# A change to a kernel

A Trainium2 kernel in raw Bass. Each change is traced through the code before it is run; then its result is given, and at the end why.

## The inputs

From the reference program:

~~~python
D_MODEL = 1024
BATCH = 1
SEQ = 1024
DEPTH = 2
CHUNK = 64
HEAD_DIM = 64
A_Q_HEADS = 8
A_KV_HEADS = 2
A_WINDOW = 128
A_WINDOW_CHUNKS = A_WINDOW // CHUNK
B_HEADS = 8
SB_BLOCK = 128
C_HEADS = 16
C_LEFT_CHUNKS = 8
C_REL_CLIP = 256
C_REL_SIZE = (CHUNK - 1) + C_REL_CLIP + 1
T5_BUCKETS = 32
T5_MAX_DIST = 128
N_GROUPS = 4
EXPERTS_PER_GROUP = 8
N_EXPERTS = N_GROUPS * EXPERTS_PER_GROUP
D_EXPERT = 512
MOE_TOP_K = 2
MOE_BLOCK = 128
DEEPNORM_ALPHA = (2 * DEPTH) ** 0.25
DEEPNORM_BETA = (8 * DEPTH) ** -0.25
LN_EPS = 1e-5
NEG_INF = -1e30
N_EVEN = (DEPTH + 1) // 2
N_ODD = DEPTH // 2
A_Q_W = A_Q_HEADS * HEAD_DIM
A_KV_W = A_KV_HEADS * HEAD_DIM
B_W = B_HEADS * HEAD_DIM
AB_SPLIT_SIZES = (A_Q_W, A_KV_W, A_KV_W, B_W, B_W, B_W)
AB_IN = sum(AB_SPLIT_SIZES)
AB_OUT = A_Q_W + B_W
C_W = C_HEADS * HEAD_DIM
kernel_name = "hybrid_swa_stickbreak_chunkattn_hmoe"
_drawn_inputs = setup_inputs
def setup_inputs(seed: int = 0) -> dict:
    key = jax.random.key(seed)
    ks = jax.random.split(key, 18)
    f32 = jnp.float32
    nrm = lambda k, shape, sc: jax.random.normal(k, shape, f32) * sc
    return {
        "x": nrm(ks[0], (BATCH, SEQ, D_MODEL), 1.0),
        "ab_w_in": nrm(ks[1], (N_EVEN, D_MODEL, AB_IN), D_MODEL ** -0.5),
        "ab_w_out": nrm(ks[2], (N_EVEN, AB_OUT, D_MODEL), AB_OUT ** -0.5 * DEEPNORM_BETA),
        "ab_sinks": nrm(ks[3], (N_EVEN, A_Q_HEADS), 0.5),
        "t5_bias": nrm(ks[4], (T5_BUCKETS, A_Q_HEADS), 0.5),
        "c_w_in": nrm(ks[5], (N_ODD, D_MODEL, 3 * C_W), D_MODEL ** -0.5),
        "c_w_out": nrm(ks[6], (N_ODD, C_W, D_MODEL), C_W ** -0.5 * DEEPNORM_BETA),
        "c_rel_bias": nrm(ks[7], (N_ODD, C_HEADS, C_REL_SIZE), 0.5),
        "ln_gain": 1.0 + nrm(ks[8], (DEPTH, 2, D_MODEL), 0.02),
        "ln_bias": nrm(ks[9], (DEPTH, 2, D_MODEL), 0.02),
        "moe_w_group": nrm(ks[10], (DEPTH, D_MODEL, N_GROUPS), D_MODEL ** -0.5),
        "moe_b_group": nrm(ks[11], (DEPTH, N_GROUPS), 0.01),
        "moe_w_router": nrm(ks[12], (DEPTH, N_GROUPS, D_MODEL, EXPERTS_PER_GROUP), D_MODEL ** -0.5),
        "moe_b_router": nrm(ks[13], (DEPTH, N_GROUPS, EXPERTS_PER_GROUP), 0.01),
        "moe_w_gate": nrm(ks[14], (DEPTH, N_EXPERTS, D_MODEL, D_EXPERT), D_MODEL ** -0.5),
        "moe_w_up": nrm(ks[15], (DEPTH, N_EXPERTS, D_MODEL, D_EXPERT), D_MODEL ** -0.5),
        "moe_w_down": nrm(ks[16], (DEPTH, N_EXPERTS, D_EXPERT, D_MODEL), D_EXPERT ** -0.5 * DEEPNORM_BETA),
    }
def setup_inputs(seed=0):
    import zlib
    import numpy as np
    out = dict(_drawn_inputs(seed))
    spreads = {}
    factors = {'ab_sinks': 25.416,
     'c_rel_bias': 2.957,
     'moe_b_group': 17.033,
     'moe_b_router': 7.258,
     't5_bias': 2.956}
    for name, (base, spread) in spreads.items():
        noise = np.random.default_rng([zlib.crc32(name.encode()), seed]).standard_normal(out[name].shape)
        drawn = base * np.exp(spread * noise) if base else spread * noise
        out[name] = jnp.asarray(drawn.astype(out[name].dtype))
    for name, factor in factors.items():
        out[name] = (out[name] * factor).astype(out[name].dtype)
    return out
~~~

## The kernel

This version passes the check below. Parts that the changes do not touch are left out, as marked.

~~~python
import math
from contextlib import ExitStack
import numpy as np
import concourse.bass as bass
import concourse.mybir as mybir
F32 = mybir.dt.float32
F32R = mybir.dt.float32r
BF16 = mybir.dt.bfloat16
I32 = mybir.dt.int32
ALU = mybir.AluOpType
ACT = mybir.ActivationFunctionType
AX = mybir.AxisListType
P = 128
SEQ = 1024
D = 1024
TILES = SEQ // P
CH = D // P
DH = 64
BANK = 512
CHUNK = 64
ALPHA = 4 ** 0.25
LN_EPS = 1e-5
NEG = -1e30
GROUPS, PER_GROUP = 4, 8
EXPERTS = GROUPS * PER_GROUP
FF = 512
FCH = FF // P
PAIRS = 2 * SEQ
EXTRA = PAIRS // P - 1
BLOCKS = EXPERTS + EXTRA
NO_ROW = 4 * PAIRS
LINE_A, LINE_C = 384, 768
SLOT_W = 4096
KB = 256
AT_X_HI, AT_X_LO, AT_ROWS, AT_WORK = 0, 32, 64, 96
# ... lines 36 to 69 left out
        self.index = {(j.m, j.pair.n): i for i, j in enumerate(self.jobs)}
# ... lines 71 to 132 left out
    def __init__(self, eng, sem, base=0):
        self.eng, self.sem, self.base, self.n = eng, sem, base, 0
    def link(self, ins):
        self.n += 1
        ins.then_inc(self.sem, 1)
        self.eng.wait_ge(self.sem, self.base + self.n)
def build(nc, x, ab_w_in, ab_w_out, ab_sinks, t5_bias, c_w_in, c_w_out, c_rel_bias, ln_gain, ln_bias,
          moe_w_group, moe_b_group, moe_w_router, moe_b_router, moe_w_gate, moe_w_up, moe_w_down, out):
    ctx = ExitStack()
    with ctx:
# ... lines 143 to 147 left out
        lines_a_dram = nc.dram_tensor("bias_lines_a", [8, LINE_A], F32)
# ... lines 149 to 152 left out
        ident = sb("ident", [P, P])
        psum = ctx.enter_context(nc.psum_tensor("psum", [P, 8 * BANK], F32))
        def bank(b, n=1):
            return psum[:, b * BANK:(b + n) * BANK]
# ... lines 157 to 159 left out
        w_pair = sb("w_pair", [P, 2, TILES])
        slot_rows = sb("slot_rows", [P, BLOCKS, 2], I32)
        plan = sb("plan", [P, EXTRA + 2], I32)
        stats = sb("stats", [P, 4, 20])
# ... lines 164 to 172 left out
        def place(kb, elements, dt=F32):
            names[0] += 1
            assert kb * 1024 + elements * (2 if dt == BF16 else 4) <= ARENA_KB * 1024
            return nc.alloc_sbuf_tensor_at(f"arena_{names[0]}", [P, elements], dt, offset=arena0 + int(kb * 1024))[:]
# ... lines 177 to 189 left out
        def sems(*names):
            made = [nc.alloc_semaphore(n) for n in names]
            phase_sems.extend(made)
            return made
# ... lines 194 to 286 left out
                    def keep_tile(t):
                        for g in (2 * t, 2 * t + 1):
                            act.wait_ge(turned, g + 1)
                            split_hi(act, cols_of(x_hi, g % 2, g // 2), by_chunk(g % 4)).then_inc(hi_kept, 1)
# ... lines 291 to 310 left out
                    def keep_tile(t):
                        for g in (2 * t, 2 * t + 1):
                            dve.wait_ge(hi_kept, g + 1)
                            split_lo(dve, cols_of(x_lo, g % 2, g // 2), by_chunk(g % 4),
                                     cols_of(x_hi, g % 2, g // 2)).then_inc(lo_kept, 1)
# ... lines 316 to 337 left out
                def tensor(pe, project):
                    def turn_tile(t):
                        pe.wait_ge(x_in[t], 16)
                        for g in (2 * t, 2 * t + 1):
                            if g >= 4:
                                pe.wait_ge(lo_kept, g - 3)
                            transpose_group(pe, bank(g % 4), rows_all[:, g // 2, :], 4 * (g % 2), 4, CH
                                            ).then_inc(turned, 1)
                    def first_halves(i):
                        for part in range(2):
                            project(i, 0, part)
                    pe.wait_ge(ident_ready, 2)
                    for t in range(5):
                        turn_tile(t)
                    first_halves(0)
                    turn_tile(5)
                    first_halves(1)
                    turn_tile(6)
                    first_halves(2)
                    turn_tile(7)
                    pe.wait_ge(lo_kept, 2 * TILES)
                self.half_ready = lambda pe: pe.wait_ge(lo_kept, TILES)
                self.sync, self.gpsimd, self.scalar, self.vector, self.tensor = sync, gpsimd, scalar, vector, tensor
        def attention(layer, lead):
# ... lines 362 to 417 left out
            B_TURN, B_PROJ, B_OUT = 4, 6, 7
# ... lines 419 to 440 left out
            def _(sp):
                def fetch_bias(n):
                    pair = plan.pairs[n]
                    if n == 0:
                        sp.wait_ge(lines_a_out if pair.kind == "a" else lines_c_out, 16)
                    for h in range(2):
                        need(sp, s_read[h], TILES * (n - 1))
                    for h in range(2):
                        head = pair.p + 4 * h if pair.kind == "a" else 2 * pair.p + h
                        rows = (bias_rows(lines_a_dram, LINE_A, head, width) if pair.kind == "a" else
                                bias_rows(lines_c_dram, LINE_C, head, width))
                        sp.dma_start(bias[n % 2][h], rows).then_inc(bias_in[n % 2], 16)
                lead.sync(sp)
                fetch_bias(0)
                for n in range(len(plan.pairs)):
                    for at, i in enumerate(plan.fills[n]):
                        sp.wait_ge(lo_ready, i if plan.slot[i - 1] == plan.slot[i] else 1)
                        fetch_job(sp, layer, i)
                        if at == 0 and n + 1 < n_soft:
                            fetch_bias(n + 1)
                sp.wait_ge(proj_done, 2 * len(plan.jobs))
                for c in range(4):
                    fetch_out(sp, layer, c)
            @block.tensor
            def _(pe):
                def project(i, g, part):
                    steps = ((w_hi[w_slot(i)], x_hi), (w_hi[w_slot(i)], x_lo), (w_lo[w_slot(i)], x_hi))
                    for a in range(12 * part, 12 * part + 12):
# ... lines 469 to 477 left out
                        mm = pe.matmul(job_bank(i, g), w[:, c * P:(c + 1) * P], xs[:, c, half_cols(g)],
# ... lines 479 to 499 left out
                def turn(s, h, what):
# ... lines 501 to 505 left out
                    for b in range(4 * g, min(pair.blocks[t], 4 * g + 4)):
                        mm = pe.transpose(bank(B_TURN + h)[:, (b - 4 * g) * P:(b - 4 * g + 1) * P],
                                          probs_of(s, h)[:, b * P:(b + 1) * P], ident[:])
                    mm.then_inc(t_ready[h], 1)
                def turn_values(s, h):
# ... lines 511 to 513 left out
                    for j in range(4):
                        mm = pe.transpose(bank(B_TURN + h)[:, j * P:(j + 1) * P],
                                          v_t[:, (4 * h + j) * P:(4 * h + j + 1) * P], ident[:])
                    mm.then_inc(t_ready[h], 1)
                def apply(s):
# ... lines 519 to 524 left out
                    for b in range(pair.blocks[t]):
                        for h in range(2):
                            mm = pe.matmul(bank(B_OUT)[DH * h:DH * (h + 1), (t % 4) * P:(t % 4 + 1) * P],
# ... lines 528 to 530 left out
                    mm.then_inc(o_ready, 1)
# ... lines 532 to 555 left out
            def keep_turned(eng, copy, s, h, what):
                pair, t = plan.at(s)
                a, b = (0, min(pair.blocks[t], 4) * P) if what == "low" else (BANK, pair.blocks[t] * P)
                eng.wait_ge(t_ready[h], plan.group[s][what] + 1)
                need(eng, o_ready, s - 1)
                copy(probs_t[s % 2][h][:, a:b], bank(B_TURN + h)[:, 0:b - a]).then_inc(t_copied[h], 1)
            def free_for(eng, i):
# ... lines 563 to 567 left out
                elif job.m == K and plan.before(n) is not None:
                    for h in range(2):
                        eng.wait_ge(s_ready[h], TILES * (plan.before(n) + 1))
            @block.scalar
            def _(act):
# ... lines 573 to 577 left out
                def keep_half(i, g):
# ... lines 579 to 584 left out
                    if job.m == Q:
                        act.mul(q_hi[b][:, cols], job_bank(i, g), DH ** -0.5).then_inc(hi_kept, 1)
                    elif job.m == K:
                        act.copy(k_hi[kv][:, cols], job_bank(i, g)).then_inc(hi_kept, 1)
                    if g == 1 and plan.first <= i + 2 < len(plan.jobs):
                        split_w(i + 2)
                def keep_values(s, h):
                    pair, _ = plan.at(s)
                    act.wait_ge(t_ready[h], plan.group[s]["values"] + 1)
                    if plan.before(pair.n) is not None:
                        act.wait_ge(o_ready, TILES * (plan.before(pair.n) + 1))
                    act.copy(v_r[pair.kv][:, half_cols(h)], bank(B_TURN + h)).then_inc(t_copied[h], 1)
                def soft(s, h):
# ... lines 598 to 602 left out
                    act.activation(probs_a[s % 2][h][:, 0:ahead + nk], biased[h][:, 0:ahead + nk], ACT.Exp,
                                   bias=low[s % 2][h], scale=-1.0, accum_out=rowsum[s % 2][h]
# ... lines 605 to 640 left out
            def _(dve):
                chain = Chain(dve, dve_seq)
# ... lines 643 to 645 left out
                def keep_half(i, g):
# ... lines 647 to 651 left out
                    else:
                        dve.wait_ge(hi_kept, plan.nth_split[i, g] + 1)
# ... lines 654 to 659 left out
                    else:
                        old = [n for m, n in plan.index if m == V and n < job.pair.n]
                        if old:
                            for h in range(2):
                                dve.wait_ge(t_ready[h], plan.group[TILES * max(old)]["values"] + 1)
# ... lines 665 to 685 left out
                def scale(s):
                    pair, t = plan.at(s)
                    for h in range(2):
                        dve.wait_ge(e_ready[h], s + 1)
                        ins = dve.reciprocal(recip[s % 2][h], rowsum[s % 2][h])
                    chain.link(ins)
                    for h in range(2):
                        mine = probs_of(s, h)[:, 0:pair.blocks[t] * P]
                        dve.tensor_scalar(mine, mine, recip[s % 2][h], None, ALU.mult).then_inc(p_ready[h], 1)
# ... lines 695 to 743 left out
            def _(pool):
                lead.gpsimd(pool)
                chain = Chain(pool, pool_seq)
                for n in range(n_soft):
                    pool.wait_ge(bias_in[n % 2], 32 * (n // 2 + 1))
                    first = CHUNK if n_a else 0
                    for h in range(2):
                        if first:
                            pool.memset(bias[n % 2][h][0:CHUNK, width - first:width], NEG)
                        pool.memset(bias[n % 2][h][0:CHUNK, 0:CHUNK], NEG)
                        ins = pool.memset(bias[n % 2][h][CHUNK:P, width - first - CHUNK:width], NEG)
                    ins.then_inc(bias_ready, 1)
                if has_b:
                    pool.wait_ge(lo_ready, 3)
                    pool.wait_ge(bias_ready, n_soft)
                    chain.link(pool.memset(floor, 0.0))
                    chain.link(pool.affine_select(out=floor[:, SEQ - P:SEQ], in_=floor[:, SEQ - P:SEQ],
                                                  compare_op=ALU.is_gt, fill=1.0, base=0,
                                                  pattern=[[-1, P]], channel_multiplier=1))
                    for h in range(2):
                        pool.wait_ge(t_ready[h], plan.groups_to(soft_steps - 1))
                    for h in range(2):
                        ins = pool.memset(left[h][:, SEQ:SEQ + 1], 1.0)
                    ins.then_inc(consts_ready, 1)
                    pool.wait_ge(consts_ready, 1)
                    for s in range(soft_steps, plan.steps):
                        pair, t = plan.at(s)
                        nk = pair.blocks[t] * P
                        for h in range(2):
                            pool.wait_ge(left_ready[h], s - soft_steps + 1)
                            pool.wait_ge(t_ready[h], plan.groups_to(s - 1))
                            pool.tensor_tensor(probs_b[h][:, 0:nk], left[h][:, SEQ - nk + 1:SEQ + 1],
                                               left[h][:, SEQ - nk:SEQ], ALU.subtract).then_inc(p_ready[h], 1)
        def norm_begin(dve, rows, t, chain, var_ready):
            st = stats[:, t % 4, :]
            dve.bn_stats(st[:, 0:6], rows[:, 0:BANK])
            chain.link(dve.bn_stats(st[:, 6:12], rows[:, BANK:D]))
            chain.link(dve.bn_aggr(st[:, 12:14], st[:, 0:12]))
            dve.tensor_scalar(st[:, 14:15], st[:, 13:14], LN_EPS, None, ALU.add).then_inc(var_ready, 1)
        def norm_root(act, t, var_ready, root_ready):
            st = stats[:, t % 4, :]
            act.wait_ge(var_ready, t + 1)
            act.activation(st[:, 15:16], st[:, 14:15], ACT.Sqrt).then_inc(root_ready, 1)
        def norm_scale(dve, t, chain, root_ready, scale_ready):
            st = stats[:, t % 4, :]
            dve.wait_ge(root_ready, t + 1)
            chain.link(dve.reciprocal(st[:, 16:17], st[:, 15:16]))
            dve.tensor_scalar(st[:, 17:18], st[:, 12:13], st[:, 16:17], -1.0, ALU.mult, ALU.mult
                              ).then_inc(scale_ready, 1)
        def norm_apply(act, rows, t, scale_ready, normed):
            st = stats[:, t % 4, :]
            act.wait_ge(scale_ready, t + 1)
            act.activation(rows, rows, ACT.Identity, bias=st[:, 17:18], scale=st[:, 16:17]).then_inc(normed, 1)
        def norm_gain(eng, rows, gain, t, normed, gained):
            eng.wait_ge(normed, t + 1)
            eng.tensor_tensor(rows, rows, gain, ALU.mult).then_inc(gained, 1)
        def norm_shift(pool, rows, shift, t, gained, shifted):
            pool.wait_ge(gained, t + 1)
            pool.tensor_tensor(rows, rows, shift, ALU.add).then_inc(shifted, 1)
        AT_W_HI, AT_W_LO = AT_WORK + 12, AT_WORK + 44
        class MixerOut:
            def __init__(self, layer, moe):
# ... lines 806 to 811 left out
                (x_in, par_in, gain_in, yh_kept, yl_kept, wh_ready, wl_ready, mix_ready, added, var_ready, root_ready,
                 normed, x_turned, x_kept, x1_out, log_ready, log_kept, chain_sem, chosen_sent, rank_ready, ones_sent,
                 list_done, slots_ready, exp_sent, exp_done, count_done, extra_sent, extra_done, extras_ready) = sems(
# ... lines 815 to 822 left out
                T, G, E = TILES, GROUPS, EXPERTS
# ... lines 824 to 844 left out
                ended = pen(EXTRA * E).rearrange("p (j e) -> p j e", j=EXTRA)
# ... lines 846 to 848 left out
                B_TURN, B_LOG, B_LIST, B_COUNT, B_EXTRA = 4, 6, 7, 3, 3
                def rank_bank(g):
                    return bank(B_LIST if g == 0 else g - 1)
                def sync(sp):
# ... lines 853 to 877 left out
                    for t in range(T):
                        sp.wait_ge(normed, t + 1)
                        sp.dma_start(x1_dram[t * P:(t + 1) * P, :], rows_all[:, t, :]).then_inc(x1_out, 16)
                    sp.wait_ge(mix_ready, T)
                def tensor(pe):
                    def router(t):
                        pe.wait_ge(normed, t + 1)
                        if t >= 1:
                            pe.wait_ge(x_kept, t)
                        for half in range(2):
                            mm = transpose_group(pe, bank(B_TURN + half), rows_all[:, t, :], 4 * half, 4, CH)
                        mm.then_inc(x_turned, 1)
                    def route_logits(t):
# ... lines 891 to 895 left out
                        for c in range(CH):
                            mm = pe.matmul(bank(B_LOG)[:, 0:G + E], x_t[:, c * P:(c + 1) * P], w_route[:, c, :],
                                           start=(c == 0), stop=(c == CH - 1))
                        mm.then_inc(log_ready, 1)
                    def ranks(g):
                        pe.wait_ge(chosen_sent, g + 1)
                        if g > 0:
                            pe.wait_ge(added, T)
                        for i, t in enumerate(ROUTE_GROUPS[g]):
                            cols = rank_bank(g)[:, i * E:(i + 1) * E]
                            mm = pe.matmul(cols, before_bf[:], chosen[:, t, :], start=True, stop=(t == 0))
                            if t > 0:
                                mm = pe.matmul(cols, ones_bf[:], so_far[:, t, :], start=False, stop=True)
                        mm.then_inc(rank_ready, 1)
                    def lists(g):
                        for i in range(2 * len(ROUTE_GROUPS[g])):
                            f = ENTRY[g] + i
                            pe.wait_ge(ones_sent, f + 1)
                            mm = pe.matmul(bank(B_LIST)[:, 0:E], at_slot[:, i, :], at_block[:, i, :],
                                           start=(f == 0), stop=(f == ENTRIES - 1), skip_group_check=True)
                        mm.then_inc(list_done, 1)
# ... lines 917 to 921 left out
                    def quarter(t, q):
                        half = q // 2
                        for a in range(12 * (q % 2), 12 * (q % 2) + 12):
                            mm = product(t, half, a % CH, a // CH)
                        return mm
                    for c in range(CH):
                        for k in range(3):
# ... lines 929 to 935 left out
                            for t in range(2):
                                for half in range(2):
                                    mm = product(t, half, c, k, skip_group_check=True)
                                if k == 2 and c == CH - 1:
                                    mm.then_inc(mix_ready, 1)
                    for t in range(2, T):
                        turned = 0 if t == 2 else t - 1
                        pe.wait_ge(added, t - 1)
# ... lines 944 to 969 left out
                def list_extras(pe):
                    for f in range(ENTRIES):
                        pe.wait_ge(extra_sent, 1)
                        mm = pe.matmul(bank(B_EXTRA)[:, 0:EXTRA], at_slot_x[:, f, :], at_block_x[:, f, :],
                                       start=(f == 0), stop=(f == ENTRIES - 1))
                    mm.then_inc(extra_done, 1)
# ... lines 976 to 1000 left out
                def vector(dve):
                    chain = Chain(dve, chain_sem)
# ... lines 1003 to 1008 left out
                    def norm(t):
                        rows, st = rows_all[:, t, :], stats[:, t % 4, :]
# ... lines 1011 to 1013 left out
                        dve.scalar_tensor_tensor(out=rows, in0=rows, scalar=ALPHA, in1=bank(2 * (t % 2), 2),
                                                 op0=ALU.mult, op1=ALU.add).then_inc(added, 1)
                        dve.wait_ge(added, t + 1)
# ... lines 1017 to 1021 left out
                        dve.wait_ge(root_ready, t + 1)
                        L(dve.reciprocal(st[:, 16:17], st[:, 15:16]))
                        dve.scalar_tensor_tensor(out=rows, in0=rows, scalar=st[:, 16:17], in1=gain_bias[:, 1, :],
                                                 op0=ALU.mult, op1=ALU.add).then_inc(normed, 1)
# ... lines 1026 to 1029 left out
                    def choose(g):
# ... lines 1031 to 1055 left out
                        for i in range(nt):
                            ins = dve.tensor_tensor(se[:, i, :].rearrange("p (g e) -> p g e", g=G),
# ... lines 1058 to 1071 left out
                        ins = dve.tensor_tensor(chosen[:, ts, :], ones[0], ones[1], ALU.add)
                        for t in group[:-1]:
                            L(ins)
                            ins = dve.tensor_tensor(so_far[:, t + 1, :], so_far[:, t, :], chosen[:, t, :], ALU.add)
                        ins.then_inc(chosen_sent, 1)
                        dve.wait_ge(chosen_sent, g + 1)
                        t = group[-1]
                        ins = dve.tensor_tensor(so_far[:, t + 1, :], so_far[:, t, :], chosen[:, t, :], ALU.add)
                        if g == len(ROUTE_GROUPS) - 1:
                            ins.then_inc(chosen_sent, 1)
                        else:
                            L(ins)
                    def select(g):
# ... lines 1085 to 1095 left out
                        for i in range(2 * nt):
                            f = f0 + i
                            dve.tensor_scalar(at_slot[:, i, :], iota_cols[:], rank[:, f:f + 1], None, ALU.is_equal)
                            dve.tensor_scalar(at_block[:, i, :], down_cols[:], key[:, f:f + 1], pair_id[:, f:f + 1],
                                              ALU.is_equal, ALU.mult).then_inc(ones_sent, 1)
# ... lines 1101 to 1136 left out
                    dve.tensor_tensor(gap, m2, m1, ALU.subtract).then_inc(exp_sent, 1)
                    dve_links[0] = chain.n
                def pair_weights(dve):
                    chain = Chain(dve, chain_sem, dve_links[0])
# ... lines 1141 to 1149 left out
                def plan_extras(dve):
                    chain = Chain(dve, chain_sem, dve_links[0])
# ... lines 1152 to 1166 left out
                def mark_extras(dve):
                    chain = Chain(dve, chain_sem, dve_links[0])
                    L = chain.link
                    L(dve.tensor_scalar(blk, rank, float(P), None, ALU.is_ge))
                    for k in range(2, SEQ // P):
                        L(dve.scalar_tensor_tensor(out=blk, in0=rank, scalar=float(k * P), in1=blk,
                                                   op0=ALU.is_ge, op1=ALU.add))
                    L(dve.scalar_tensor_tensor(out=rank_in, in0=blk, scalar=-float(P), in1=rank,
                                               op0=ALU.mult, op1=ALU.add))
                    L(dve.tensor_tensor(work_x, one, start.unsqueeze(1).to_broadcast([P, ENTRIES, E]), ALU.mult))
                    L(dve.tensor_reduce(col, work_x, AX.X, ALU.add))
                    L(dve.tensor_scalar(none, blk, 0.0, float(NO_ROW), ALU.is_equal, ALU.mult))
                    L(dve.tensor_tensor(col, col, blk, ALU.add))
                    L(dve.scalar_tensor_tensor(out=col, in0=col, scalar=-1.0, in1=none, op0=ALU.add, op1=ALU.add))
# ... lines 1181 to 1183 left out
                    dve.tensor_tensor(at_block_x, at_block_x,
                                      pair_id[:].unsqueeze(2).to_broadcast([P, ENTRIES, EXTRA]), ALU.mult)
# ... lines 1186 to 1188 left out
                    dve_links[0] += chain.n
                def keep_extras(dve):
                    chain = Chain(dve, chain_sem, dve_links[0])
                    L = chain.link
                    dve.wait_ge(extra_done, 1)
                    marked = bank(B_EXTRA)[:, 0:EXTRA]
                    L(dve.tensor_scalar(empty_x[:, 0:EXTRA], marked, 0.0, float(NO_ROW), ALU.is_equal, ALU.mult))
                    L(dve.scalar_tensor_tensor(out=listed_x[:, 0:EXTRA], in0=marked, scalar=-1.0,
                                               in1=empty_x[:, 0:EXTRA], op0=ALU.add, op1=ALU.add))
# ... lines 1198 to 1207 left out
        ln_pars = place(176, 2 * D).rearrange("p (k n) -> p k n", k=2)
        ln_in = lasting_sems("ln_in")[0]
        class Moe:
            def __init__(self, layer):
# ... lines 1212 to 1219 left out
                self.sems = [nc.alloc_semaphore(s + self.n) for s in names]
# ... lines 1221 to 1223 left out
                self.raw = [place(AT_GATE, SLOT_W), place(0, SLOT_W), place(16, SLOT_W)]
                self.w_hi = [place(32 + 16 * w, SLOT_W, F32R) for w in range(3)]
                self.w_lo = [place(80 + 16 * w, SLOT_W, F32R) for w in range(3)]
                self.src = [moe_w_gate[layer].rearrange("e (p c) f -> e p (c f)", c=CH),
                            moe_w_up[layer].rearrange("e (p c) f -> e p (c f)", c=CH),
                            moe_w_down[layer].rearrange("e (p c) n -> e p (c n)", c=FCH)]
            def prime(self, pool):
                res_free = self.sems[-1]
                prime(pool, self.sems + self.extra_sems + [res_free])
            def fetch_half(self, sp, e, w, s, sem=None):
                cols = slice(s * SLOT_W // 2, (s + 1) * SLOT_W // 2)
                sp.dma_start(self.raw[w][:, cols], self.src[w][bass.ds(e, 1), :, cols].rearrange("o p n -> (o p) n")
# ... lines 1236 to 1239 left out
            def run(self, before, combine):
                n = self.n
                (hi0, hi1, hi2, lo0, lo1, lo2, gate_done, up_done, down_done, xt_ready,
                 xh_kept, xl_kept, act_ready, h_ready, ht_ready, hh_kept, hl_kept, y_act, y_dve, rows_ready,
                 res_free) = self.sems
                (x_raw, x_hi_w, x_w, x_idx, x_row, x_turn, x_colh, x_cols, x_up, x_act, x_h, x_ht, x_hth, x_htl,
                 x_down, x_y) = self.extra_sems
                phase_sems.extend(self.sems + self.extra_sems)
                rows_in0, rows_in1, y_out0, y_out1, x_rows_in, x_out, rows_sent = sems(
# ... lines 1249 to 1252 left out
                B_GATE, B_UP, B_XT, B_HT, B_Y = (0, 1), 2, 3, 5, 6
                pen = Pen(128)
                w_hi, w_lo = self.w_hi, self.w_lo
                rows = [pen(D) for _ in range(2)]
# ... lines 1257 to 1267 left out
                def extra_blocks(eng, body):
                    count = eng.value_load(plan[0:1, EXTRA:EXTRA + 1], min_val=0, max_val=EXTRA)
                    with eng.If(count > 0):
                        with eng.Fori(0, EXTRA) as j:
                            with eng.If(j < count):
# ... lines 1273 to 1276 left out
                def column(block, k):
                    return slot_rows[:, bass.ds(block, 1), k:k + 1].rearrange("p o k -> p (o k)")
                def mm_in(pe, w, b, o, wait_hi, wait_lo):
                    wait_hi()
                    for k, (cs, ws) in enumerate(((c_hi[b], w_hi[w]), (c_lo[b], w_hi[w]), (c_hi[b], w_lo[w]))):
                        if k == 2:
                            wait_lo()
                        for c in range(CH):
                            mm = pe.matmul(bank(o), cs[:, c * P:(c + 1) * P], ws[:, c * FF:(c + 1) * FF],
                                           start=(k == 0 and c == 0), stop=(k == 2 and c == CH - 1))
                    return mm
                def mm_down(pe, wait_hi, wait_lo):
                    wait_hi()
                    for k, (hs, ws) in enumerate(((h_hi, w_hi[DOWN]), (h_lo, w_hi[DOWN]), (h_hi, w_lo[DOWN]))):
                        if k == 2:
                            wait_lo()
                        for s in range(2):
                            for c in range(FCH):
                                mm = pe.matmul(bank(B_Y + s), hs[:, c * P:(c + 1) * P],
                                               ws[:, c * D + s * BANK:c * D + (s + 1) * BANK],
                                               start=(k == 0 and c == 0), stop=(k == 2 and c == FCH - 1),
                                               skip_group_check=True)
                    return mm
                def turn_rows(pe, b):
                    for g in range(2):
                        mm = transpose_group(pe, bank(B_XT + g), rows[b], 4 * g, 4, CH)
                    return mm
                block = open_block()
                @block.sync
                def _(sp):
                    before.sync(sp)
                    for w in (1, 2):
                        self.fetch(sp, 0, w)
                    sp.wait_ge(lo_ready[GATE], 1 + 2)
                    self.fetch(sp, 1, GATE)
                    def refill(w, e):
                        for s in range(2):
                            sp.wait_ge(lo_ready[w], 1 + 2 * (e - 1) + s + 1)
                            self.fetch_half(sp, e, w, s)
                    for e in range(EXPERTS - 2):
                        refill(UP, e + 1)
                        refill(GATE, e + 2)
                        refill(DOWN, e + 1)
                    refill(UP, EXPERTS - 1)
                    refill(DOWN, EXPERTS - 1)
                    for k, src in enumerate((ln_gain, ln_bias)):
                        sp.dma_start(ln_pars[:, k, :], src[self.layer, 1:2, :].to_broadcast([P, D])
                                     ).then_inc(ln_in, 16)
                    def more(j):
                        e = sp.value_load(plan[0:1, bass.ds(j, 1)], min_val=0, max_val=EXPERTS - 1)
                        sp.wait_ge(x_w, 1 + j)
                        settle(sp)
                        for w in range(3):
                            self.fetch(sp, e, w, x_raw)
                    for w in range(3):
                        sp.wait_ge(lo_ready[w], 1 + 2 * EXPERTS)
                    sp.wait_ge(before.extras_ready, 1)
                    count = extra_blocks(sp, more)
                    sp.wait_ge(x_w, 1 + count)
                    settle(sp)
                    sp.wait_ge(rows_sent, 1)
                    combine.first_rows(sp)
                @block.gpsimd
                def _(pool):
                    def gather(b, token, sem):
                        pool.indirect_dma_start(out=rows[b], out_offset=None, in_=x1_dram,
# ... lines 1343 to 1349 left out
                    for b in range(2):
                        ins = pool.memset(rows[b], 0.0)
                    ins.then_inc(rows_ready, 1)
                    pool.wait_ge(before.x1_out, 16 * TILES)
# ... lines 1354 to 1388 left out
                @block.tensor
                def _(pe):
# ... lines 1391 to 1407 left out
                    def step(e, i, b, last):
                        if not last:
# ... lines 1410 to 1419 left out
                        if last:
# ... lines 1421 to 1450 left out
                @block.scalar
                def _(act):
# ... lines 1453 to 1462 left out
                    act.wait_ge(before.x1_out, 16 * TILES)
# ... lines 1464 to 1466 left out
                    def step(e, i, b, last):
# ... lines 1468 to 1470 left out
                        if not last:
# ... lines 1472 to 1475 left out
                        if not last:
# ... lines 1477 to 1484 left out
                        act.copy(res[b][:, 0:BANK], bank(B_Y)).then_inc(y_act, 1)
# ... lines 1486 to 1501 left out
                @block.vector
                def _(dve):
# ... lines 1504 to 1515 left out
                    dve.wait_ge(before.x1_out, 16 * TILES)
# ... lines 1517 to 1521 left out
                    def step(e, i, b, last):
                        if not last:
# ... lines 1524 to 1528 left out
                        dve.tensor_tensor(hid, act_g, bank(B_UP), ALU.mult).then_inc(h_ready, 1)
                        if not last:
# ... lines 1531 to 1533 left out
                        if not last:
# ... lines 1535 to 1537 left out
                        elif not last:
# ... lines 1539 to 1543 left out
                        dve.tensor_copy(res[b][:, BANK:2 * BANK], bank(B_Y + 1)).then_inc(y_dve, 1)
                    each(step)
                    def more(j):
                        for w in range(3):
                            dve.wait_ge(x_hi_w, 1 + 3 * j + w + 1)
                            ins = split_lo(dve, w_lo[w], self.raw[w], w_hi[w])
                        ins.then_inc(x_w, 1)
                        dve.wait_ge(x_colh, 1 + j + 1)
                        split_lo(dve, c_lo[0], bank(B_XT, 2), c_hi[0]).then_inc(x_cols, 1)
                        dve.wait_ge(x_act, 1 + j + 1)
                        dve.tensor_tensor(hid, act_g, bank(B_UP), ALU.mult).then_inc(x_h, 1)
                        dve.wait_ge(x_hth, 1 + j + 1)
                        split_lo(dve, h_lo, bank(B_HT), h_hi).then_inc(x_htl, 1)
                        dve.wait_ge(x_down, 1 + j + 1)
                        dve.tensor_copy(res[0], bank(B_Y, 2)).then_inc(x_y, 1)
                    before.keep_extras(dve)
                    dve.wait_ge(y_out[0], 8 * EXPERTS)
                    extra_blocks(dve, more)
        rows_in = lasting_sems(*[f"sum_rows{b}" for b in range(4)])
        class Combine:
            def __init__(self, layer):
                self.layer, self.last = layer, layer == 1
                self.firsts = [place(AT_WORK + kb, D) for kb in (44, 62, 70, 32)]
                self.seconds = [place(AT_WORK + kb, D) for kb in (48, 66, 74, 40)]
                self.rows = [place(AT_ROWS + 4 * t, D) for t in range(TILES)]
            def fetch_rows(self, sp, t):
                both = o_dram[2 * t * P:2 * (t + 1) * P, :].rearrange("(p k) d -> p k d", k=2)
                sp.dma_start(self.firsts[t % 4], both[:, 0, :]).then_inc(rows_in[t % 4], 16)
                sp.dma_start(self.seconds[t % 4], both[:, 1, :]).then_inc(rows_in[t % 4], 16)
                sp.dma_start(self.rows[t], x1_dram[t * P:(t + 1) * P, :]).then_inc(rows_in[t % 4], 16)
            def rows_here(self, eng, t):
                eng.wait_ge(rows_in[t % 4], 48 * (2 * self.layer + t // 4 + 1))
            def first_rows(self, sp):
                for t in range(2):
                    self.fetch_rows(sp, t)
            def begin(self):
# ... lines 1580 to 1592 stand in the diff
                        if t >= 4:
                            sp.wait_ge(summed, t - 3)
                        self.fetch_rows(sp, t)
# ... lines 1596 to 1645 stand in the diff
                        keep_half(1, 0)
                        keep_tile(7)
                def vector(dve, split_w=None, keep_half=None):
                    chain = Chain(dve, chain_sem)
                    def keep_tile(t):
                        for g in (2 * t, 2 * t + 1):
# ... lines 1652 to 1677 stand in the diff
                            transpose_group(pe, bank(g % 2), rows[t], 4 * (g % 2), 4, CH).then_inc(turned, 1)
# ... lines 1679 to 1686 stand in the diff
                    turn_tile(6)
                    first_halves(2)
                    turn_tile(7)
                    pe.wait_ge(lo_kept, 2 * TILES)
                self.half_ready = lambda pe: pe.wait_ge(lo_kept, TILES)
                self.sync, self.gpsimd, self.scalar, self.vector, self.tensor = sync, gpsimd, scalar, vector, tensor
                return self
            def run(self):
                self.begin()
                block = open_block()
                @block.sync
                def _(sp):
                    self.sync(sp)
                @block.gpsimd
                def _(pool):
                    self.gpsimd(pool)
                @block.scalar
                def _(act):
                    self.scalar(act)
# ... lines 1706 to 1711 stand in the diff
            with ctx2:
                f(*a)
            past_sems.extend(phase_sems)
            phase_sems.clear()
        ctx2 = None
        lead = Load
        for layer in range(2):
            phase(lambda: attention(layer, lead()))
            moe, combine = Moe(layer), Combine(layer)
            phase(lambda: moe.run(MixerOut(layer, moe), combine))
            lead = combine.begin
        phase(combine.run)
_INS = ["x", "ab_w_in", "ab_w_out", "ab_sinks", "t5_bias", "c_w_in", "c_w_out", "c_rel_bias", "ln_gain", "ln_bias",
        "moe_w_group", "moe_b_group", "moe_w_router", "moe_b_router", "moe_w_gate", "moe_w_up", "moe_w_down"]
def kernel(**inputs):
    import concourse.bacc as bacc
    from concourse.bass_utils import run_bass_kernel_spmd
    nc = bacc.Bacc("TRN2", target_bir_lowering=False, num_devices=1)
    arrays, args = {}, []
    for name in _INS:
        a = np.ascontiguousarray(inputs[name])
        arrays[f"in_{name}"] = a
        args.append(nc.dram_tensor(f"in_{name}", a.shape, mybir.dt.from_np(a.dtype), kind="ExternalInput").ap())
    out = nc.dram_tensor("out_rows", (1, SEQ, D), F32, kind="ExternalOutput").ap()
    build(nc, *args, out)
    r = run_bass_kernel_spmd(nc, [arrays], core_ids=[0])
    return r.results[0]["out_rows"]
~~~

## The check

Each version is built for the chip and then run in the instruction-level simulator with its race detector on. The run must end, and the outputs must be finite and agree with the reference within bounds. A version can fail by a data race, a semaphore race, a deadlock, NaN or inf, wrong values, a read of memory that it has not written, or a refusal by the build. The simulator fills memory that was never written with NaN and refuses most reads of bytes that still belong to an earlier tile.

## Change 1, to the kernel above

~~~diff
--- before.py
+++ after.py
@@ -1580,13 +1580,26 @@
                 layer, last, rows = self.layer, self.last, self.rows
                 firsts, seconds = self.firsts, self.seconds
                 n = f"_c{layer}"
-                (scaled, summed, added, var_ready, root_ready, scale_ready, normed, gained, shifted, turned, hi_kept,
-                 lo_kept, out_done, chain_sem) = sems(*[s + n for s in (
+                (scaled, summed, added, var_ready, root_ready, scale_ready, normed, gained, shifted, ended, turned,
+                 hi_kept, lo_kept, out_done, chain_sem) = sems(*[s + n for s in (
                      "scaled", "summed", "added", "var_ready", "root_ready", "scale_ready", "normed", "gained",
-                     "shifted", "turned", "hi_kept", "lo_kept", "out_done", "chain")])
+                     "shifted", "ended", "turned", "hi_kept", "lo_kept", "out_done", "chain")])
                 dst = out[0] if last else x2_dram
+                diagonals = [[place(AT_WORK + 56 + 0.5 * (2 * b + k), P) for k in range(2)] for b in range(3)]
+                whole = (3, TILES - 1) if last else (TILES - 1,)
+                shared = [t for t in range(TILES) if t not in whole]
                 def sum_banks(t):
-                    return bank(2 + 2 * (t % 2), 2)
+                    return bank(2 + 2 * (t % 3), 2)
+                def tile_ended(eng, t):
+                    if t in whole:
+                        eng.wait_ge(ended, whole.index(t) + 1)
+                    else:
+                        eng.wait_ge(shifted, shared.index(t) + 1)
+                def tile_normed(eng, t):
+                    if t in whole:
+                        eng.wait_ge(ended, whole.index(t) + 1)
+                    else:
+                        eng.wait_ge(normed, shared.index(t) + 1)
                 def sync(sp):
                     for t in range(2, TILES):
                         self.rows_here(sp, t - 2)
@@ -1596,50 +1609,69 @@
                         if 3 <= t < 6 and not last:
                             fetch_job(sp, 1, t - 3)
                     for t in range(TILES):
-                        sp.wait_ge(shifted, t + 1)
+                        tile_ended(sp, t)
                         sp.dma_start(dst[t * P:(t + 1) * P, :], rows[t]).then_inc(out_done, 16)
                     sp.wait_ge(out_done, 16 * TILES)
                 def gpsimd(pool):
                     pool.wait_ge(ln_in, 32 * (layer + 1))
-                    for t in range(TILES):
-                        norm_gain(pool, rows[t], ln_pars[:, 0, :], t, normed, gained)
-                        norm_shift(pool, rows[t], ln_pars[:, 1, :], t, gained, shifted)
-                def scale_first(act, t):
-                    self.rows_here(act, t)
-                    if t >= 2:
-                        act.wait_ge(added, t - 1)
-                    act.mul(sum_banks(t), firsts[t % 4], w_pair[:, 0, t:t + 1]).then_inc(scaled, 1)
+                    for i, t in enumerate(shared):
+                        pool.wait_ge(normed, i + 1)
+                        pool.tensor_tensor(rows[t], rows[t], ln_pars[:, 0, :], ALU.mult).then_inc(gained, 1)
+                        pool.wait_ge(gained, i + 1)
+                        pool.tensor_tensor(rows[t], rows[t], ln_pars[:, 1, :], ALU.add).then_inc(shifted, 1)
+                def scale(act, t):
+                    if t >= 3:
+                        act.wait_ge(summed, t - 2)
+                    for k in range(2):
+                        ins = act.mul(diagonals[t % 3][k], ident[:], w_pair[:, k, t:t + 1])
+                    ins.then_inc(scaled, 1)
                 def act_norm(act, t):
+                    st = stats[:, t % 4, :]
                     norm_root(act, t, var_ready, root_ready)
-                    norm_apply(act, rows[t], t, scale_ready, normed)
+                    if t not in whole:
+                        act.wait_ge(scale_ready, shared.index(t) + 1)
+                        act.activation(rows[t], sum_banks(t), ACT.Identity, bias=st[:, 17:18], scale=st[:, 16:17]
+                                       ).then_inc(normed, 1)
                 def add(dve, t):
-                    dve.wait_ge(scaled, t + 1)
-                    dve.scalar_tensor_tensor(out=sum_banks(t), in0=seconds[t % 4],
-                                             scalar=w_pair[:, 1, t:t + 1], in1=sum_banks(t),
-                                             op0=ALU.mult, op1=ALU.add).then_inc(summed, 1)
                     dve.wait_ge(summed, t + 1)
-                    dve.scalar_tensor_tensor(out=rows[t], in0=rows[t], scalar=ALPHA, in1=sum_banks(t),
+                    dve.scalar_tensor_tensor(out=sum_banks(t), in0=rows[t], scalar=ALPHA, in1=sum_banks(t),
                                              op0=ALU.mult, op1=ALU.add).then_inc(added, 1)
                 def moments(dve, chain, t):
                     dve.wait_ge(added, t + 1)
-                    norm_begin(dve, rows[t], t, chain, var_ready)
+                    norm_begin(dve, sum_banks(t), t, chain, var_ready)
+                def finish(dve, chain, t):
+                    st = stats[:, t % 4, :]
+                    if t not in whole:
+                        dve.wait_ge(root_ready, t + 1)
+                        chain.link(dve.reciprocal(st[:, 16:17], st[:, 15:16]))
+                        dve.tensor_scalar(st[:, 17:18], st[:, 12:13], st[:, 16:17], -1.0, ALU.mult, ALU.mult
+                                          ).then_inc(scale_ready, 1)
+                        return
+                    chain.link(dve.scalar_tensor_tensor(out=sum_banks(t), in0=sum_banks(t), scalar=st[:, 12:13],
+                                                        in1=ln_pars[:, 0, :], op0=ALU.subtract, op1=ALU.mult))
+                    dve.wait_ge(root_ready, t + 1)
+                    chain.link(dve.reciprocal(st[:, 16:17], st[:, 15:16]))
+                    dve.scalar_tensor_tensor(out=rows[t], in0=sum_banks(t), scalar=st[:, 16:17],
+                                             in1=ln_pars[:, 1, :], op0=ALU.mult, op1=ALU.add).then_inc(ended, 1)
                 def scalar(act, split_w=None, keep_half=None):
                     def keep_tile(t):
                         for g in (2 * t, 2 * t + 1):
                             act.wait_ge(turned, g + 1)
                             split_hi(act, cols_of(x_hi, g % 2, g // 2), by_chunk(g % 2)).then_inc(hi_kept, 1)
-                    scale_first(act, 0)
+                    for t in range(3):
+                        scale(act, t)
                     for t in range(TILES):
-                        if t + 1 < TILES:
-                            scale_first(act, t + 1)
                         if t >= 1:
                             act_norm(act, t - 1)
-                        if t >= 3 and not last:
-                            keep_tile(t - 3)
+                        if t + 3 < TILES:
+                            scale(act, t + 3)
+                        if t >= 4 and not last:
+                            keep_tile(t - 4)
                         if 4 <= t < 7 and not last:
                             split_w(t - 4)
                     act_norm(act, TILES - 1)
                     if not last:
+                        keep_tile(4)
                         keep_tile(5)
                         keep_half(0, 0)
                         keep_tile(6)
@@ -1652,26 +1684,39 @@
                             dve.wait_ge(hi_kept, g + 1)
                             split_lo(dve, cols_of(x_lo, g % 2, g // 2), by_chunk(g % 2),
                                      cols_of(x_hi, g % 2, g // 2)).then_inc(lo_kept, 1)
+                    dve.wait_ge(ln_in, 32 * (layer + 1))
                     for t in range(TILES):
                         add(dve, t)
                         if t >= 1:
-                            norm_scale(dve, t - 1, chain, root_ready, scale_ready)
+                            finish(dve, chain, t - 1)
                         moments(dve, chain, t)
-                        if t >= 3 and not last:
-                            keep_tile(t - 3)
+                        if t >= 4 and not last:
+                            keep_tile(t - 4)
                         if 4 <= t < 7 and not last:
                             split_w(t - 4)
-                    norm_scale(dve, TILES - 1, chain, root_ready, scale_ready)
+                    finish(dve, chain, TILES - 1)
                     if not last:
+                        keep_tile(4)
                         keep_tile(5)
                         keep_half(0, 0)
                         keep_tile(6)
                         keep_half(1, 0)
                         keep_half(2, 0)
                         keep_tile(7)
-                def tensor(pe, project):
+                def weigh(pe, t):
+                    pe.wait_ge(scaled, t + 1)
+                    self.rows_here(pe, t)
+                    if t >= 3:
+                        tile_normed(pe, t - 3)
+                    for k, src in enumerate((firsts[t % 4], seconds[t % 4])):
+                        for half in range(2):
+                            mm = pe.matmul(bank(2 + 2 * (t % 3) + half), diagonals[t % 3][k],
+                                           src[:, half * BANK:(half + 1) * BANK], start=(k == 0), stop=(k == 1),
+                                           skip_group_check=True)
+                    mm.then_inc(summed, 1)
+                def tensor(pe, project=None):
                     def turn_tile(t):
-                        pe.wait_ge(shifted, t + 1)
+                        tile_ended(pe, t)
                         for g in (2 * t, 2 * t + 1):
                             if g >= 2:
                                 pe.wait_ge(lo_kept, g - 1)
@@ -1679,8 +1724,18 @@
                     def first_halves(i):
                         for part in range(2):
                             project(i, 0, part)
-                    for t in range(5):
-                        turn_tile(t)
+                    if last:
+                        for t in range(TILES):
+                            weigh(pe, t)
+                        return
+                    weigh(pe, 0)
+                    weigh(pe, 1)
+                    for t in range(TILES):
+                        if t + 2 < TILES:
+                            weigh(pe, t + 2)
+                        if t >= 3:
+                            turn_tile(t - 3)
+                    tile_normed(pe, 5)
                     first_halves(0)
                     turn_tile(5)
                     first_halves(1)
@@ -1706,6 +1761,9 @@
                 @block.vector
                 def _(dve):
                     self.vector(dve)
+                @block.tensor
+                def _(pe):
+                    self.tensor(pe)
         def phase(f, *a):
             nonlocal ctx2
             ctx2 = ExitStack()
~~~

### Trace

1. Hunks in order.
 - Semaphores: `ended` is added.
 - New F32 `diagonals` [P, 128], six of 0.5 KB, from AT_WORK + 56.
 - `whole` is (7,) in layer 0 and (3, 7) in the last; `shared` is the rest.
 - `sum_banks` becomes banks 2-3, 4-5, 6-7 by t % 3. `tile_ended` and `tile_normed` are new.
 - sync stores wait through `tile_ended`.
 - gpsimd handles only `shared`, with counts by index.
 - ScalarE: `scale_first` becomes `scale` (diagonals). `act_norm` reads PSUM and writes `rows[t]`.
 - VectorE: `add` leaves its result in PSUM, `moments` reads PSUM, `finish` is new.
 - ScalarE and VectorE loops: `keep_tile` moves from t-3 to t-4, and `keep_tile(4)` comes after the loop.
 - TensorE: `weigh` is new, `tensor` is interleaved, and `run` gains a tensor block.

2. Space. Each diagonal is 128 × 4 = 512 bytes, so six end at AT_WORK + 59, which is 152 to 155 KB. `firsts` lie at 140-144, 158-162, 166-170 and 128-132. `seconds` lie at 144-148, 162-166, 170-174 and 136-140. `rows` lie at 64-96, x_hi and x_lo at 0-64, and `ln_pars` at 176-184. None of these overlaps 152-155. The layer 1 weight slots that `fetch_job` and `split_w` fill during this lead are left out, so an overlap there cannot be judged from the printed lines. Buffers written by `keep_half` come after `act_norm(7)`, hence after the last `weigh`.

3. Operand rules. `weigh` multiplies an F32 diagonal by F32 rows, 512 columns into one bank, with PSUM output. diag.T @ src equals w[p] * src[p], and k = 0, 1 accumulate both rows. For each bank, `start=(k == 0)` comes first and `stop` second. The two halves are different banks, so neither clears the other's bits. In `add`, in0 is SBUF and in1 is PSUM, one PSUM tensor input. In `finish`, in0 is PSUM and in1 is `ln_pars` in SBUF, also one. PSUM writes are fp32. GpSimd touches only `rows` and `ln_pars`. `act.mul` with a [P, 1] operand was used before. These are legal.

4. Could the zeros of the diagonal meet NaN? Row p now depends on every partition of `firsts`. The load fills all 128 partitions from `o_dram` rows of the tile's pairs, and `self.rows_here(pe, t)` precedes the read. The old code used every one of those rows too, so a NaN there would already have reached an output.

5. Removed ScalarE `rows_here`. Who now orders the loads? PE waits 48*(2*layer + t//4 + 1), then increments `summed`. VectorE reads `rows[t]` only after `summed >= t+1`. ScalarE writes `rows[t]` after `scale_ready`, which follows `added`. The chain closes. The refill of slot t % 4 for tile 4 waits `summed >= 1`, for tile 7 `summed >= 4`, which means `weigh(3)` has completed. The same wait keeps later increments away from PE's earlier `rows_in` wait.

6. Diagonal reuse. `scale(3)` waits `summed >= 1`, `scale(7)` waits `summed >= 5`, i.e. `weigh(4)`, the user of slot 1. `scaled` rises once per tile, on the second multiply; ScalarE is strict FIFO, so the first is finished too.

7. PSUM reuse. `weigh(3)` waits `tile_normed(0)`: normed >= 1. In the last layer `weigh(6)` waits `tile_normed(3)`: ended >= 1, and `weigh(7)` waits tile 4: shared index 3, normed >= 4. Tile 4 is the fourth tile that ScalarE normalises, so the count matches. `normed` follows the statistics through var, root and scale_ready, so VectorE's reads are finished as well. `ended` is put on VectorE's last read of the banks.

8. VectorE hazards in `finish` for a whole tile. The mean at `st[:, 12:13]` came from a linked `bn_aggr`. The first operation overwrites the banks after the linked `bn_stats`. The chain link covers the intermediate before the last operation reads it. The value is (x - mean) * gain, then * rstd + shift, equal to the old result. `dve.wait_ge(ln_in, 32 * (layer + 1))` covers `ln_pars`.

9. `stats` has four slots. Does `moments(6)` overwrite slot 2 while ScalarE still reads it for tile 2? `add(6)` follows `weigh(6)`, and the earlier `weigh(5)` waited normed >= 3. Tile 2 is finished. For t = 4 against tile 0, `weigh(3)` waited normed >= 1. It closes.

10. Deadlock, last layer. PE `weigh(t)` needs normed of t-3, made by ScalarE in trip t-2 from `finish(t-3)` in VectorE's trip t-2. ScalarE trip t waits `summed >= t+1` for `scale(t+3)`; that needs `scaled` from trip t-3. No cycle appears. `finish(3)` runs in trip 4, ahead of `weigh(6)`. The end `finish(7)` needs root 8, from `act_norm(7)`, which for a whole tile waits for nothing but `var_ready`.

11. Deadlock, layer 0. PE trip 3: `weigh(5)`, then `turn_tile(0)` gives turned 2. ScalarE trip 4: `act_norm(3)`, `scale(7)` on summed 5, then `keep_tile(0)` on turned 1, 2. VectorE trip 4 has `add(4)` on summed 5, then `keep_tile(0)`. PE trip 4: `weigh(6)` needs normed 4, issued by ScalarE before its keep; then `turn_tile(1)` needs lo_kept 1, 2. PE trip 5: `weigh(7)` needs normed 5, from ScalarE trip 5 ahead of `keep_tile(1)`; VectorE trip 5 needs summed 6, already issued in PE trip 3. PE trip 7: `turn_tile(4)` needs lo_kept 7, 8 from VectorE trip 7, which needs summed 8 from PE trip 5. All advance.

12. After the loop, `keep_tile(4)` needs turned 10, issued before `first_halves(0)`. `keep_tile(5)` follows `turn_tile(5)` as before. Turned-bank reuse on banks 0 and 1 still has `lo_kept >= g-1`.

13. Projection banks. `B_PROJ` is 6, and banks 6-7 now serve tiles 2 and 5. `tile_normed(pe, 5)` waits normed >= 6 before `first_halves(0)`. The body of `job_bank` is left out. Under the old schedule banks 4-5 could hold tile 7 at job 0, so job 0 could not use them safely. Tiles 6 and 7 use 2-5 now as well. Later attention work on PE comes after `lo_kept >= 16`, which implies tile 7 ended.

14. Stores. `tile_ended` for tile 3 in the last layer waits ended 1, tile 4 waits shifted 4, tile 7 waits ended 2. GpSimd's counts run over the same `shared` list. Ordered.

15. Weighing. No printed line yields a race, a cycle or a wrong value. The riskiest new access is the projection into banks 6-7 behind tile 5, closed by `tile_normed(pe, 5)`. The unprinted weight placement near 152-155 KB is the remaining doubt. The forecast is a pass.

Verdict before the run: it passes the check (chance of passing: 80 in 100).

### Result

The version passed the check. It also gave the right result on a Trainium2 chip.

## Why change 1 passed

A near version failed with a data race:

~~~text
RaceCondition: Single-core race (core 0)
WRITE(arena_148_12794) without proper synchronization with prior op WRITE(arena_21_69) that updates ln_in to 16, but this WRITE only waited on ln_in >= 0. The prior op is SDMA packets on HWDGE queue of SP (qSPDynamicHW) engines 0,1,2,3,4,5,6,7,8,9,10,11,12,13,14,15 (#268 on engine 0).
Prior Instruction I-6010 :  SP DMACopy out=[dt.float32@arena_21_69_set:[[2048, 128], [1, 1024]]] in=[dt.float32@in_ln_gain_set+1024:[[0, 128], [1, 1024]]] queue=qSPDynamicHW mode=Copy oob_is_err=True cce_op=AluOpType.bypass single_packet=False ant_dge_precooked=True  update:S[ln_in]+=16
[cut]
~~~

From that version to this one:

~~~diff
--- before.py
+++ after.py
@@ -1586,5 +1586,5 @@
                      "shifted", "ended", "turned", "hi_kept", "lo_kept", "out_done", "chain")])
                 dst = out[0] if last else x2_dram
-                diagonals = [[place(AT_WORK + 78 + 0.5 * (2 * b + k), P) for k in range(2)] for b in range(3)]
+                diagonals = [[place(AT_WORK + 56 + 0.5 * (2 * b + k), P) for k in range(2)] for b in range(3)]
                 whole = (3, TILES - 1) if last else (TILES - 1,)
                 shared = [t for t in range(TILES) if t not in whole]
@@ -1662,12 +1662,15 @@
                         scale(act, t)
                     for t in range(TILES):
-                        act_norm(act, t)
+                        if t >= 1:
+                            act_norm(act, t - 1)
                         if t + 3 < TILES:
                             scale(act, t + 3)
-                        if t >= 3 and not last:
-                            keep_tile(t - 3)
+                        if t >= 4 and not last:
+                            keep_tile(t - 4)
                         if 4 <= t < 7 and not last:
                             split_w(t - 4)
+                    act_norm(act, TILES - 1)
                     if not last:
+                        keep_tile(4)
                         keep_tile(5)
                         keep_half(0, 0)
~~~

The change could most easily have broken at the six new buffers. `diagonals` starts at `AT_WORK + 56`, which is 96 + 56 = 152 KB. Six pieces of 0.5 KB end at 155 KB, clear of the printed `rows`, `firsts` and `seconds` and of `ln_pars` at 176 to 184 KB.

The near version used `AT_WORK + 78`, so the pieces ran from 174 to 177 KB. `diagonals[2][0]` and `diagonals[2][1]` lay at 176 and 176.5 KB, inside the gain half of `ln_pars`. The message's prior write matches that half: `in_ln_gain`, rows 2048 elements apart, 1024 written, raising `ln_in` to 16. The second write, `arena_148_12794`, is likely the `act.mul` in `scale(act, 2)`. The message says it waited only on `ln_in >= 0`, and `scale` has no `ln_in` wait. The deciding rule comes from the code and the message: an SP DMA's write and a compute engine's write to overlapping bytes need an ordering wait.

The shown diff also delays `act_norm` and `keep_tile` by a trip; the message does not concern that.

PSUM reuse is kept by `tile_normed(pe, t - 3)` in `weigh`. `tile_normed(pe, 5)` orders the first projection behind tile 5's use of banks 6 and 7; that this projection writes bank 6 is inferred from `B_PROJ`, since the body of `job_bank` is not printed. What a run without those waits would report: not run. The chip result was right as well.

The trace in hindsight. The forecast was right. Step 2 decided it: it placed the diagonals at 152 to 155 KB and `ln_pars` at 176 to 184, the very pair that the near version made overlap. Steps 5 to 7 and 9 to 11 close the other reuse and waiting questions, and their counts recompute. Step 2 left open the weight slots because those lines are left out; the passed check as a whole shows no harm from an overlap there in the simulator. Step 13 inferred from the old schedule which banks `job_bank` may use; its body is not printed, so that part was a guess, although the wait it names is real.

To carry over. When a change adds buffers at hand-chosen arena offsets, compute the last piece's end against every live neighbour, including parameters loaded in an earlier phase whose semaphore the new writer does not wait on.
